# A change to a kernel

A Trainium2 kernel in raw Bass for eight cores. Each change is traced through the code before it is run; then its result is given, and at the end why.

## The inputs

From the reference program:

~~~python
D_MODEL = 1024
BATCH = 32
SEQ = 256
DEPTH = 4
DEC_BATCH = 4
DEC_SEQ = 2048
PAST_LEN = 256
GRID_W = 64
N_MIXERS = 3
D_FF = 4 * D_MODEL
D_RNN = D_MODEL
LRU_BLOCK = 256
N_LRU_BLOCKS = D_RNN // LRU_BLOCK
LRU_CONV_W = 4
LRU_C = 8.0
CONF_CONV_W = 31
NA_HEAD_DIM = 64
NA_HEADS = D_MODEL // NA_HEAD_DIM
NA_WIN_ROWS = 8
NA_WIN_COLS = 16
Q_BLOCK = 128
ATT_SCALE = NA_HEAD_DIM ** -0.5
EPS = 1e-6
N_LRU_LAYERS = (DEPTH + 2) // 3
N_CONV_LAYERS = (DEPTH + 1) // 3
N_NA_LAYERS = DEPTH // 3
F32 = jnp.float32
def setup_inputs(seed: int = 0) -> dict:
    key = jax.random.key(seed)
    ks = iter(jax.random.split(key, 48))
    def nrm(shape, s):
        return jax.random.normal(next(ks), shape, F32) * s
    d = D_MODEL
    u = jax.random.uniform(next(ks), (N_LRU_LAYERS, 2, D_RNN), F32, 0.9, 0.999)
    a_base = u ** (1.0 / LRU_C)
    lru_lambda = jnp.log(a_base) - jnp.log1p(-a_base)
    return {
        'x_prompt': nrm((BATCH, SEQ, d), 1.0),
        'x_sample': nrm((DEC_BATCH, DEC_SEQ, d), 1.0),
        'state_lru': nrm((DEC_BATCH, N_LRU_LAYERS, 2, D_RNN), 0.5),
        'cache_k': nrm((DEC_BATCH, N_NA_LAYERS, PAST_LEN, NA_HEADS, NA_HEAD_DIM), 1.0),
        'cache_v': nrm((DEC_BATCH, N_NA_LAYERS, PAST_LEN, NA_HEADS, NA_HEAD_DIM), 1.0),
        'c': nrm((DEC_BATCH, d), 1.0),
        'c_ctx': nrm((d,), 1.0),
        'w_mod': nrm((DEPTH, d, 6 * d), 0.5 * d ** -0.5),
        'b_mod': nrm((DEPTH, 6 * d), 0.02),
        'w_ff1': nrm((DEPTH, d, D_FF), d ** -0.5),
        'w_ff2': nrm((DEPTH, D_FF, d), D_FF ** -0.5),
        'lru_w_in': nrm((N_LRU_LAYERS, d, 2 * D_RNN), d ** -0.5),
        'lru_conv_w': nrm((N_LRU_LAYERS, LRU_CONV_W, D_RNN), LRU_CONV_W ** -0.5),
        'lru_conv_b': nrm((N_LRU_LAYERS, D_RNN), 0.02),
        'lru_w_a': nrm((N_LRU_LAYERS, 2, N_LRU_BLOCKS, LRU_BLOCK, LRU_BLOCK), LRU_BLOCK ** -0.5),
        'lru_b_a': nrm((N_LRU_LAYERS, 2, D_RNN), 0.02),
        'lru_w_x': nrm((N_LRU_LAYERS, 2, N_LRU_BLOCKS, LRU_BLOCK, LRU_BLOCK), LRU_BLOCK ** -0.5),
        'lru_b_x': nrm((N_LRU_LAYERS, 2, D_RNN), 0.02),
        'lru_lambda': lru_lambda,
        'lru_w_out': nrm((N_LRU_LAYERS, D_RNN, d), D_RNN ** -0.5),
        'conf_w_pw1': nrm((N_CONV_LAYERS, d, 2 * d), d ** -0.5),
        'conf_b_pw1': nrm((N_CONV_LAYERS, 2 * d), 0.02),
        'conf_dw_w': nrm((N_CONV_LAYERS, CONF_CONV_W, d), CONF_CONV_W ** -0.5),
        'conf_dw_b': nrm((N_CONV_LAYERS, d), 0.02),
        'conf_ln_g': 1.0 + nrm((N_CONV_LAYERS, d), 0.02),
        'conf_ln_b': nrm((N_CONV_LAYERS, d), 0.02),
        'conf_w_pw2': nrm((N_CONV_LAYERS, d, d), d ** -0.5),
        'conf_b_pw2': nrm((N_CONV_LAYERS, d), 0.02),
        'na_w_qkv': nrm((N_NA_LAYERS, d, 3 * d), d ** -0.5),
        'na_w_o': nrm((N_NA_LAYERS, d, d), d ** -0.5),
        'na_rpb': nrm((N_NA_LAYERS, NA_HEADS, 2 * NA_WIN_ROWS - 1, 2 * NA_WIN_COLS - 1), 0.1),
        'final_g': 1.0 + nrm((d,), 0.02),
    }
~~~

## The kernel

This version passes the check below. Parts that the changes do not touch are left out, as marked.

~~~python
import numpy as np
from contextlib import ExitStack
import concourse.bass as bass
import concourse.mybir as mybir
from concourse.bass_utils import run_bass_kernel_spmd
F32 = mybir.dt.float32
BF16 = mybir.dt.bfloat16
ALU = mybir.AluOpType
AF = mybir.ActivationFunctionType
T = 2048
D = 1024
NCH = 8
TB = 512
NTB = 4
# ... lines 15 to 19 left out
def _smalls_layout():
# ... lines 21 to 45 left out
    add('one', 8)
    return off, cur
SM_OFF, SM_N = _smalls_layout()
def _fm(v):
    v = np.asarray(v, np.float32)
    lead = v.shape[:-1]
    a = v.reshape(lead + (8, 128))
# ... lines 53 to 59 stand in the diff
        self.engine = engine
        self.held = {}
    def wait_ge(self, sem, value):
        if value > self.held.get(sem.name, 0):
            self.engine.wait_ge(sem, value)
            self.held[sem.name] = value
# ... lines 66 to 85 left out
ITEMS = att_items()
NIT = len(ITEMS)
LOOK = 4
LOC = [0]
for it_ in ITEMS:
# ... lines 91 to 97 stand in the diff
                tiles += [('lin', l // 3, n), ('lax', l // 3, n), ('lout', l // 3, n)]
        elif l % 3 == 1:
            tiles += [('pw1', 0, g) for g in range(4)]
            tiles += [('diag', 0, c) for c in range(NCH)]
            tiles += [('pw2', 0, hf) for hf in range(2)]
        else:
# ... lines 104 to 115 stand in the diff
TILE_DMAS = {'lin': 2, 'lax': 4, 'qk': 2, 'pw1': 2, 'diag': 0}
TILE_READY = []
slot_dmas = [0] * 4
for n_, t_ in enumerate(TILES):
    slot_dmas[n_ % 4] += TILE_DMAS.get(t_[0], 1)
    TILE_READY.append(16 * slot_dmas[n_ % 4])
def build_program():
    nc = bass.Bass("TRN2", target_bir_lowering=False)
    def din(name, shape):
        return nc.dram_tensor(name, list(shape), F32, kind="ExternalInput").ap()
    def dout(name, shape):
        return nc.dram_tensor(name, list(shape), F32, kind="ExternalOutput").ap()
    xin = din('xin', [D, T])
    smalls_d = din('smalls', [128, SM_N])
    w_mod = din('w_mod', [4, D, 6 * D])
# ... lines 131 to 148 left out
    with es:
        def sb(name, shape, dt):
            return es.enter_context(nc.sbuf_tensor(name, list(shape), dt))
        xT = sb('xT', [128, NCH, T], F32)
        h = sb('h', [128, NCH, T], BF16)
        wr = [sb('wr%d' % i, [128, 4096], BF16) for i in range(4)]
        sm = sb('smalls_sb', [128, SM_N], F32)
        mod = sb('mod', [128, 4, 48], F32)
        ones = sb('ones', [128, 128], BF16)
        scb = sb('scb', [128, 8], BF16)
        stt = sb('stt', [128, 256], F32)
        cch = sb('cch', [128, 2, 32], F32)
        scr = sb('scr', [128, 18752], F32)
# ... lines 162 to 168 stand in the diff
        s_sty = [sem('st_y%d' % i) for i in range(4)]
# ... lines 170 to 177 stand in the diff
        s_stt, s_ly, s_lres = sem('stt'), sem('ly'), sem('lres')
        s_pw1, s_sg, s_zp, s_dg, s_dw, s_zc = sem('pw1'), sem('sg'), sem('zp'), sem('dg'), sem('dw'), sem('zc')
        s_zst, s_cst, s_cln, s_csq = sem('zst'), sem('cst'), sem('cln'), sem('csq')
        s_t1, s_zs, s_pw2, s_ctm, s_cres = sem('t1'), sem('zs'), sem('pw2'), sem('ctm'), sem('cres')
        s_ninit, s_qkv, s_qev, s_kev, s_kt = sem('ninit'), sem('qkv'), sem('qev'), sem('kev'), sem('kt')
        s_vev, s_va, s_S, s_ts, s_exp = sem('vev'), sem('va'), sem('S'), sem('ts'), sem('exp')
        s_pv, s_on, s_tr, s_ot, s_no, s_nres = sem('pv'), sem('on'), sem('tr'), sem('ot'), sem('no'), sem('nres')
        s_out = sem('out')
        def S(name, idx=None):
            o, n = SM_OFF[name]
            if idx is None:
                return sm[:, o:o + n]
            return sm[:, o + idx:o + idx + 1]
        def scr_f32(off, n):
            return scr[:, off:off + n]
        def scr_bf16(off, n):
            return scr[:, off:off + n // 2].bitcast(BF16)
        def xs(c, tb):
            return xT[:, c, tb * TB:(tb + 1) * TB]
        m_ap = S('m', 0)
        eps_ap = S('eps', 0)
        one_ap = S('one', 0)
        def n_f1(l, g, tb, c):
            return ((l * NG + g) * NTB + tb) * G + c + 1
        def n_f2(l, g, tb, oc):
            return ((l * NG + g) * NTB + tb) * NCH + oc + 1
# ... lines 204 to 206 left out
            return run * 80 + pos + 1
        def n_qkv(c, k):
# ... lines 209 to 220 stand in the diff
                return s_lmm, n_lmm(l * 4 + k, 79)
            if kind == 'pw1':
                return s_pw1, (k + 1) * 16
            if kind == 'diag':
                return s_dw, (k + 1) * 4
            if kind == 'pw2':
                return s_pw2, (k + 1) * 16
            if kind == 'wo':
                return s_no, (k + 1) * 16
            return s_qkv, n_qkv(2 * k + 1, 11)
        def tile_ready(n):
# ... lines 232 to 243 stand in the diff
        yb = scr[:, 10288:10288 + 2048].bitcast(BF16).rearrange("p (c n) -> p c n", c=2)
        lC = scr[:, 12336:12336 + 2048]
        Hd = [scr[:, 14384:14384 + 2048], scr[:, 16432:16432 + 2048]]
        HT = T // 2
# ... lines 248 to 283 left out
        bars = {}
        for l in range(LAYERS):
            bars[l, 'norm1'] = len(bars) + 1
            if l % 3 == 1:
# ... lines 288 to 295 stand in the diff
        def lru_dst(buf, d, hs, tb):
            if d == 0:
                o_ = (tb - 2 * hs) * TB
                return buf[:, o_:o_ + TB]
            hi = T - 1 - tb * TB - hs * HT
            lo = hi - TB
            return buf[:, hi:lo:-1] if lo >= 0 else buf[:, hi::-1]
        def lru_tbs(d, hs):
            return [2 * hs, 2 * hs + 1] if d == 0 else [2 * (1 - hs) + 1, 2 * (1 - hs)]
# ... lines 305 to 325 stand in the diff
                        w.wait_ge(s_lres, (run - 1) * 32 + (pos + 72 - 48) + 1)
                elif pos < 56:
# ... lines 328 to 330 left out
                return ps[:, pos % 8, :]
            def lru(l, j):
                for n in range(4):
# ... lines 334 to 338 left out
                    for cc in range(2):
                        for tb in range(NTB):
                            bank = lru_bank(run, cc * 4 + tb)
                            for k in range(NCH):
                                mm = pe.matmul(bank, win[:, k, 256 + cc * 128:256 + (cc + 1) * 128],
# ... lines 344 to 430 left out
            def attention(l):
# ... lines 432 to 498 left out
                for hf in range(2):
                    wo = wtile(('wo', 0, hf))[:, 0:4096].rearrange("p (k n) -> p k n", k=8)
                    w.wait_ge(*tile_ready(TILE_AT['wo', 0, hf]))
                    w.wait_ge(s_ot, 8 * 16)
                    for tb in range(NTB):
                        for o4 in range(4):
# ... lines 505 to 507 left out
                            for k in range(NCH):
                                mm = pe.matmul(ps[:, i % 4, :], wo[:, k, o4 * 128:(o4 + 1) * 128],
# ... lines 510 to 549 stand in the diff
                elif l % 3 == 1:
                    conf(l)
# ... lines 552 to 583 stand in the diff
                    run = j * 4 + n
# ... lines 585 to 595 left out
                    for co in range(2):
# ... lines 597 to 602 left out
                        for d in range(2):
                            idx = (j * 2 + d) * 8 + ch
                            for hs in range(2):
                                q = ((run * 2 + co) * 2 + d) * 2 + hs
                                Ah, Bh, Ch = Aset[q % 2], Bset[q % 2], Cset[q % 2]
# ... lines 608 to 613 stand in the diff
                                        act.activation(out=lru_dst(buf, d, hs, tb), in_=ps[:, pos % 8, :], func=AF.Sigmoid,
# ... lines 615 to 626 stand in the diff
                            act.activation(out=lC[:, tb * TB:(tb + 1) * TB], in_=ps[:, pos % 8, :],
                                           func=AF.Gelu_apprx_tanh).then_inc(s_lev, 1)
                            pos += 1
# ... lines 630 to 635 stand in the diff
                        w.wait_ge(s_pw1, 2 * i + 2)
                        if i >= 2:
                            w.wait_ge(s_zp, ((i - 2) // 4) * 8 + (i - 2) % 4 + 1)
                        act.activation(out=sg[i % 2], in_=ps[:, (2 * i + 1) % 8, :], func=AF.Sigmoid,
                                       bias=sm[:, ob1 + 8 + c:ob1 + 9 + c]).then_inc(s_sg, 1)
                barrier(act, w, l, 'glu')
                for c in range(NCH):
                    for tb in range(NTB):
                        i = c * 4 + tb
                        w.wait_ge(s_dw, i + 1)
                        act.activation(out=zc(c)[:, tb * TB:(tb + 1) * TB], in_=ps[:, i % 8, :], func=AF.Identity,
                                       bias=sm[:, odb + c:odb + c + 1]).then_inc(s_zc, 1)
                barrier(act, w, l, 'dw')
                for tb in range(NTB):
                    if tb:
                        w.wait_ge(s_cst, 2 * tb)
                    for c in range(NCH):
                        act.activation(out=zcb[:, c, :], in_=zc(c)[:, tb * TB:(tb + 1) * TB],
                                       func=AF.Copy).then_inc(s_zst, 1)
# ... lines 655 to 661 stand in the diff
                                       bias=sm[:, olb + c:olb + c + 1],
# ... lines 663 to 668 stand in the diff
                        w.wait_ge(s_ninit, 6)
                        w.wait_ge(s_S, c * NIT)
                        for hh in range(2):
                            act.activation(out=QTm[64 * hh:64 * hh + 64, hh, tb * TB:(tb + 1) * TB],
                                           in_=ps[64 * hh:64 * hh + 64, tb, :], func=AF.Identity,
                                           scale=0.125).then_inc(s_qev, 1)
# ... lines 675 to 689 left out
                    for n in range(NIT):
                        i, hh, ci, nchk, kind, jk, sl, cbi = ITEMS[n]
# ... lines 692 to 694 left out
                        if kind == 'loc':
                            w.wait_ge(s_ts, c * NLOC + LOC[n + 1])
                            act.activation(out=PT[n % 6], in_=tS[n % 3], func=AF.Exp, bias=cb).then_inc(s_exp, 1)
                        else:
# ... lines 699 to 723 stand in the diff
                elif l % 3 == 1:
                    conf(l)
# ... lines 726 to 768 stand in the diff
                for n in range(4):
                    run = j * 4 + n
                    for cc in range(2):
# ... lines 772 to 778 left out
                        dve.tensor_scalar(out=recp[:, cc, 1:8, 0:1], in0=recp[:, cc, 0:7, 256:257], scalar1=m_ap,
                                          scalar2=None, op0=ALU.mult).then_inc(s_lpad, 1)
# ... lines 781 to 901 left out
            def attention(l):
# ... lines 903 to 911 left out
                for c in range(NCH):
# ... lines 913 to 924 left out
                    for n in range(NIT + LOOK):
# ... lines 926 to 932 left out
                        if n >= LOOK:
                            i, hh, ci, nchk, kind, jk, sl, cbi = ITEMS[n - LOOK]
                            if ci == nchk - 1:
# ... lines 936 to 945 left out
                                if hh == 1:
                                    w.wait_ge(s_tr, c * 16 + i + 1)
                                    dve.tensor_copy(out=oT[:, c, i * 128:(i + 1) * 128],
                                                    in_=ps[:, 7, 0:64].bitcast(BF16)).then_inc(s_ot, 1)
                for hf in range(2):
                    for tb in range(NTB):
                        for o4 in range(4):
                            oc = hf * 4 + o4
                            i = (hf * 4 + tb) * 4 + o4
                            w.wait_ge(s_no, i + 1)
                            dve.scalar_tensor_tensor(out=xs(oc, tb), in0=ps[:, i % 4, :],
                                                     scalar=mod[:, l, 16 + oc:17 + oc], in1=xs(oc, tb), op0=ALU.mult,
                                                     op1=ALU.add).then_inc(s_nres, 1)
                for i in range(2):
# ... lines 960 to 974 stand in the diff
                            v = n_f2(l, g, tb, oc)
# ... lines 976 to 986 stand in the diff
            dve.tensor_scalar(out=cch[:, 1, :], in0=cch[:, 0, :], scalar1=-16.0, scalar2=None,
# ... lines 988 to 997 stand in the diff
                elif l % 3 == 1:
                    conf(l)
# ... lines 1000 to 1010 stand in the diff
                if n >= len(TILES):
                    return
                kind, l, k = TILES[n]
                if kind == 'diag':
                    return
                slot = wr[n % 4]
                k8 = slot[:, 0:4096].rearrange("p (k n) -> p k n", k=8)
# ... lines 1018 to 1020 left out
                    w.wait_ge(*tile_done(n - 4))
# ... lines 1022 to 1030 stand in the diff
                elif kind == 'lin':
                    pool.dma_start(out=k8[:, :, 0:256], in_=rows(lru_w_in[l, :, k * 256:(k + 1) * 256])).then_inc(s, 16)
                    pool.dma_start(out=k8[:, :, 256:512],
                                   in_=rows(lru_w_in[l, :, D + k * 256:D + (k + 1) * 256])).then_inc(s, 16)
                elif kind == 'lax':
                    m4 = slot[:, 0:2048].rearrange("p (k m n) -> p k m n", k=2, m=4)
                    for d in range(2):
                        pool.dma_start(out=m4[:, :, 2 * d, :], in_=rows(lru_w_a[l, d, k])).then_inc(s, 16)
                        pool.dma_start(out=m4[:, :, 2 * d + 1, :], in_=rows(lru_w_x[l, d, k])).then_inc(s, 16)
                elif kind == 'lout':
                    pool.dma_start(out=k2, in_=rows(lru_w_out[l, k * 256:(k + 1) * 256, :])).then_inc(s, 16)
                elif kind == 'pw1':
                    pool.dma_start(out=k8[:, :, 0:256], in_=rows(conf_w_pw1[0, :, k * 256:(k + 1) * 256])).then_inc(s, 16)
                    pool.dma_start(out=k8[:, :, 256:512],
                                   in_=rows(conf_w_pw1[0, :, D + k * 256:D + (k + 1) * 256])).then_inc(s, 16)
                elif kind == 'pw2':
                    pool.dma_start(out=k8, in_=rows(conf_w_pw2[0, :, k * 512:(k + 1) * 512])).then_inc(s, 16)
                elif kind == 'qk':
                    pool.dma_start(out=k8[:, :, 0:256], in_=rows(na_w_qkv[0, :, k * 256:(k + 1) * 256])).then_inc(s, 16)
                    pool.dma_start(out=k8[:, :, 256:512],
                                   in_=rows(na_w_qkv[0, :, D + k * 256:D + (k + 1) * 256])).then_inc(s, 16)
                elif kind == 'v':
                    v8 = slot[:, 0:2048].rearrange("p (k n) -> p k n", k=8)
# ... lines 1054 to 1062 stand in the diff
            for c in range(NCH):
                if c:
# ... lines 1065 to 1081 stand in the diff
                for tb in range(NTB):
                    i = c * 4 + tb
                    w.wait_ge(s_kev, i + 1)
                    sp.dma_start(out=kv[:, c, tb * TB:(tb + 1) * TB], in_=kst[i % 2]).then_inc(s_stk[i % 2], 16)
# ... lines 1086 to 1226 left out
~~~

## The check

Each version is built for the chip and then run in the instruction-level simulator with its race detector on. The run must end, and the outputs must be finite and agree with the reference within bounds. A version can fail by a data race, a semaphore race, a deadlock, NaN or inf, wrong values, a read of memory that it has not written, or a refusal by the build. The simulator fills memory that was never written with NaN and refuses most reads of bytes that still belong to an earlier tile.

## Change 1, to the kernel above

~~~diff
--- before.py
+++ after.py
@@ -53,7 +53,7 @@
     a = np.moveaxis(a, -1, 0)
     return np.ascontiguousarray(a).reshape(128, -1)
 LAYERS = 4
-G = 4
+G = 8
 NG = DFF // (G * 128)
 class Waits:
     def __init__(self, engine):
@@ -91,7 +91,7 @@
     LOC.append(LOC[-1] + (it_[4] == 'loc'))
 NLOC = LOC[-1]
 def weight_tiles():
-    tiles = [('mod', 0, cg) for cg in range(12)]
+    tiles = []
     for l in range(LAYERS):
         if l % 3 == 0:
             for n in range(4):
@@ -104,12 +104,8 @@
             for cp in range(4):
                 tiles += [('qk', 0, cp), ('v', 0, cp)]
             tiles += [('wo', 0, hf) for hf in range(2)]
-        todo = list(range(12)) if l + 1 < LAYERS else []
         for g in range(NG):
-            tiles += [('ff1', l, g), ('ff2', l, g)]
-            for _ in range(2 if g % 2 == 0 else 1):
-                if todo:
-                    tiles.append(('mod', l + 1, todo.pop(0)))
+            tiles += [('ff1', l, 2 * g), ('ff1', l, 2 * g + 1), ('ff2', l, 2 * g), ('ff2', l, 2 * g + 1)]
     return tiles
 TILES = weight_tiles()
 TILE_AT = {t: n for n, t in enumerate(TILES)}
@@ -162,7 +158,9 @@
         ps = es.enter_context(nc.psum_tensor('ps', [128, 8, 512], F32))
         def sem(name):
             return es.enter_context(nc.semaphore(name))
-        s_ldx, s_lds, s_ctx, s_ldf, s_sts = sem('ld_x'), sem('ld_smalls'), sem('ld_ctx'), sem('ld_f'), sem('st_state')
+        s_ldx = [sem('ld_x%d' % i) for i in range(4)]
+        s_lds, s_ctx, s_ldf, s_sts = sem('ld_smalls'), sem('ld_ctx'), sem('ld_f'), sem('st_state')
+        s_m = [sem('w_mod%d' % i) for i in range(3)]
         s_w = [sem('w_slot%d' % i) for i in range(4)]
         s_stk = [sem('st_k%d' % i) for i in range(2)]
         s_stv = [sem('st_v%d' % i) for i in range(2)]
@@ -170,8 +168,8 @@
         s_bar = sem('barrier')
         s_ones, s_scb, s_cexp, s_cch = sem('ones'), sem('scb'), sem('cexp'), sem('cch')
         s_modmm, s_mod = sem('modmm'), sem('mod')
-        s_sq, s_stat, s_sqrt = sem('sq'), sem('stat'), sem('sqrt')
-        s_rec, s_tmp, s_h = sem('rec'), sem('tmp'), sem('h')
+        s_sq, s_stat, s_ln, s_rstd = sem('sq'), sem('stat'), sem('ln'), sem('rstd')
+        s_tmp, s_ha, s_hv = sem('tmp'), sem('h_act'), sem('h_dve')
         s_f1, s_relu, s_hid, s_f2, s_fres = sem('f1'), sem('relu'), sem('hid'), sem('f2'), sem('fres')
         s_lmm, s_lev, s_lpad, s_lconv = sem('lmm'), sem('lev'), sem('lpad'), sem('lconv')
         s_xfb, s_lexp, s_lbx, s_scan = sem('xfb'), sem('lexp'), sem('lbx'), sem('scan')
@@ -209,12 +207,10 @@
             return c * 12 + k + 1
         def tile_done(n):
             kind, l, k = TILES[n]
-            if kind == 'mod':
-                return s_modmm, l * 12 + k + 1
             if kind == 'ff1':
-                return s_f1, n_f1(l, k, NTB - 1, G - 1)
+                return s_f1, n_f1(l, k // 2, NTB - 1, G - 1)
             if kind == 'ff2':
-                return s_f2, n_f2(l, k, NTB - 1, NCH - 1)
+                return s_f2, n_f2(l, k // 2, NTB - 1, NCH - 1)
             if kind == 'lin' or kind == 'lax':
                 return s_lmm, n_lmm(l * 4 + k, 47)
             if kind == 'lout':
@@ -232,12 +228,12 @@
             return s_w[n % 4], TILE_READY[n]
         def wtile(t):
             return wr[TILE_AT[t] % 4]
-        sq = scr_bf16(0, 8 * 512).rearrange("p (c n) -> p c n", c=8)
-        rstd = scr_f32(2048, 512)
-        tmps = [scr_f32(2560, 512), scr_f32(3072, 512)]
-        stg = [scr_f32(4096 + 512 * i, 512) for i in range(4)]
         hid = scr_bf16(0, G * T).rearrange("p (c n) -> p c n", c=G)
-        rl = [scr_f32(4096, 512), scr_f32(4608, 512)]
+        rl = [scr_f32(8192 + 512 * i, 512) for i in range(3)]
+        rstd = [scr_f32(9728 + 512 * i, 512) for i in range(2)]
+        tmps = [scr_f32(10752 + 512 * i, 512) for i in range(3)]
+        wm = [scr_bf16(12288 + 2048 * i, 4096).rearrange("p (k n) -> p k n", k=8) for i in range(3)]
+        stg = [scr_f32(12288 + 512 * i, 512) for i in range(4)]
         recp = scr[:, 0:2 * 8 * 259].rearrange("p (c s w) -> p c s w", c=2, s=8)
         xf = scr[:, 4144:4144 + 4096].rearrange("p (c n) -> p c n", c=2)
         xfb = scr[:, 8240:8240 + 2048].bitcast(BF16).rearrange("p (c n) -> p c n", c=2)
@@ -288,8 +284,6 @@
                 bars[l, 'glu'] = len(bars) + 1
                 bars[l, 'dw'] = len(bars) + 1
             bars[l, 'mix'] = len(bars) + 1
-            bars[l, 'norm2'] = len(bars) + 1
-            bars[l, 'ffn'] = len(bars) + 1
         def barrier(e, w, l, name):
             e.drain().then_inc(s_bar, 1)
             w.wait_ge(s_bar, 3 * bars[l, name])
@@ -305,21 +299,23 @@
         def tensor_program(pe):
             w = Waits(pe)
             def mod_tile(l, cg):
-                n = TILE_AT['mod', l, cg]
-                w.wait_ge(*tile_ready(n))
-                wt = wr[n % 4][:, 0:4096].rearrange("p (k n) -> p k n", k=8)
+                n = l * 12 + cg
+                w.wait_ge(s_m[n % 3], 16 * (n // 3 + 1))
+                w.wait_ge(s_mod, 5 * l + (2 if l == 0 and cg >= 4 else 0))
                 for j in range(4):
                     col = cg * 4 + j
                     for k in range(8):
-                        mm = pe.matmul(ps[:, 7, col:col + 1], wt[:, k, j * 128:(j + 1) * 128], scb[:, k:k + 1],
+                        mm = pe.matmul(ps[:, 7, col:col + 1], wm[n % 3][:, k, j * 128:(j + 1) * 128], scb[:, k:k + 1],
                                        start=(k == 0), stop=(k == 7))
                 mm.then_inc(s_modmm, 1)
-            def stats(r):
-                for tb in range(NTB):
-                    for c in range(NCH):
-                        w.wait_ge(s_sq, (r * NTB + tb) * NCH + c + 1)
-                        mm = pe.matmul(ps[:, tb, :], ones[:], sq[:, c, :], start=(c == 0), stop=(c == NCH - 1))
-                    mm.then_inc(s_stat, 1)
+            def stats(r, tb):
+                i = r * NTB + tb
+                w.wait_ge(s_ln, i)
+                for c in range(NCH):
+                    w.wait_ge(s_sq, i * NCH + c + 1)
+                    mm = pe.matmul(ps[:, 6, :], ones[:], h[:, c, tb * TB:(tb + 1) * TB], start=(c == 0),
+                                   stop=(c == NCH - 1))
+                mm.then_inc(s_stat, 1)
             def lru_bank(run, pos):
                 if pos < 8:
                     if run % 4:
@@ -510,40 +506,51 @@
                                                oT[:, k, tb * TB:(tb + 1) * TB], start=(k == 0), stop=(k == NCH - 1))
                             mm.then_inc(s_no, 1)
             def mlp(l):
-                todo = list(range(12)) if l + 1 < LAYERS else []
+                r = 2 * l + 1
+                stats(r, 0)
+                stats(r, 1)
                 for g in range(NG):
-                    w1 = wtile(('ff1', l, g))[:, 0:4096].rearrange("p (k n) -> p k n", k=8)
-                    w2 = wtile(('ff2', l, g))[:, 0:4096].rearrange("p (k n) -> p k n", k=4)
-                    w.wait_ge(*tile_ready(TILE_AT['ff1', l, g]))
-                    for tb in range(NTB):
+                    w1 = [wtile(('ff1', l, 2 * g + i))[:, 0:4096].rearrange("p (k n) -> p k n", k=8) for i in range(2)]
+                    w2 = [wtile(('ff2', l, 2 * g + i))[:, 0:4096].rearrange("p (k n) -> p k n", k=4) for i in range(2)]
+                    for tb in range(NTB):
+                        w.wait_ge(s_ha, (r * NTB + tb + 1) * 4)
+                        w.wait_ge(s_hv, (r * NTB + tb + 1) * 4)
                         for c in range(G):
                             v = n_f1(l, g, tb, c)
+                            w.wait_ge(*tile_ready(TILE_AT['ff1', l, 2 * g + c // 4]))
                             if v > 3:
                                 w.wait_ge(s_relu, v - 3)
                             for k in range(NCH):
-                                mm = pe.matmul(ps[:, (v - 1) % 3, :], w1[:, k, c * 128:(c + 1) * 128],
+                                mm = pe.matmul(ps[:, (v - 1) % 3, :], w1[c // 4][:, k, (c % 4) * 128:(c % 4 + 1) * 128],
                                                h[:, k, tb * TB:(tb + 1) * TB], start=(k == 0), stop=(k == NCH - 1))
                             mm.then_inc(s_f1, 1)
-                    w.wait_ge(*tile_ready(TILE_AT['ff2', l, g]))
+                        if g == 0 and tb + 2 < NTB:
+                            stats(r, tb + 2)
+                        if l + 1 < LAYERS and g < 3:
+                            mod_tile(l + 1, 4 * g + tb)
                     for tb in range(NTB):
                         w.wait_ge(s_hid, n_f1(l, g, tb, G - 1))
                         for oc in range(NCH):
                             v = n_f2(l, g, tb, oc)
-                            if v > 4:
-                                w.wait_ge(s_fres, v - 4)
+                            if v > 3:
+                                w.wait_ge(s_fres, v - 3)
                             for k in range(G):
-                                mm = pe.matmul(ps[:, 3 + (v - 1) % 4, :], w2[:, k, oc * 128:(oc + 1) * 128],
+                                w.wait_ge(*tile_ready(TILE_AT['ff2', l, 2 * g + k // 4]))
+                                mm = pe.matmul(ps[:, 3 + (v - 1) % 3, :], w2[k // 4][:, k % 4, oc * 128:(oc + 1) * 128],
                                                hid[:, k, tb * TB:(tb + 1) * TB], start=(k == 0), stop=(k == G - 1))
                             mm.then_inc(s_f2, 1)
-                    for _ in range(2 if g % 2 == 0 else 1):
-                        if todo:
-                            mod_tile(l + 1, todo.pop(0))
+                            if g == NG - 1 and tb and oc == 3:
+                                stats(r + 1, tb - 1)
+                stats(r + 1, NTB - 1)
             w.wait_ge(s_scb, 1)
             w.wait_ge(s_ones, 1)
-            for cg in range(12):
+            for cg in range(4):
                 mod_tile(0, cg)
+            for tb in range(NTB):
+                stats(0, tb)
+                for cg in range(4 + 2 * tb, 6 + 2 * tb):
+                    mod_tile(0, cg)
             for l in range(LAYERS):
-                stats(2 * l)
                 barrier(pe, w, l, 'norm1')
                 if l % 3 == 0:
                     lru(l, l // 3)
@@ -552,32 +559,38 @@
                 else:
                     attention(l)
                 barrier(pe, w, l, 'mix')
-                stats(2 * l + 1)
-                barrier(pe, w, l, 'norm2')
                 mlp(l)
-                barrier(pe, w, l, 'ffn')
-            stats(2 * LAYERS)
         def scalar_program(act):
             w = Waits(act)
-            def rms(r, tb):
-                for c in range(NCH):
-                    if tb:
-                        w.wait_ge(s_stat, r * NTB + tb)
-                    act.activation(out=sq[:, c, :], in_=xs(c, tb), func=AF.Square).then_inc(s_sq, 1)
-                w.wait_ge(s_stat, r * NTB + tb + 1)
-                if tb:
-                    w.wait_ge(s_tmp, (r * NTB + tb) * NCH)
-                act.activation(out=rstd, in_=ps[:, tb, :], func=AF.Sqrt, bias=eps_ap, scale=1.0 / D).then_inc(s_sqrt, 1)
-            def norm(r, l, a):
-                w.wait_ge(s_mod, (l + 1) * 3)
-                for tb in range(NTB):
-                    rms(r, tb)
-                    for c in range(NCH):
-                        i = (r * NTB + tb) * NCH + c
-                        w.wait_ge(s_tmp, i + 1)
-                        act.activation(out=h[:, c, tb * TB:(tb + 1) * TB], in_=tmps[c % 2], func=AF.Identity,
-                                       bias=mod[:, l, a + c:a + c + 1],
-                                       scale=mod[:, l, a + 8 + c:a + 9 + c]).then_inc(s_h, 1)
+            loaded = []
+            def table(name):
+                if loaded[-1:] != [name]:
+                    act.preload_act_table_set(name)
+                    loaded.append(name)
+            def square(r, tb, c):
+                if r == 0:
+                    w.wait_ge(s_ldx[tb], 16)
+                elif r % 2 == 0:
+                    w.wait_ge(s_fres, n_f2(r // 2 - 1, NG - 1, tb, c))
+                act.activation(out=h[:, c, tb * TB:(tb + 1) * TB], in_=xs(c, tb), func=AF.Square).then_inc(s_sq, 1)
+            def root(r, tb):
+                i = r * NTB + tb
+                table('natural_log_exp_and_others')
+                w.wait_ge(s_stat, i + 1)
+                if i >= 2:
+                    w.wait_ge(s_tmp, (i - 1) * NCH)
+                act.activation(out=rstd[tb % 2], in_=ps[:, 6, :], func=AF.Ln, bias=eps_ap,
+                               scale=1.0 / D).then_inc(s_ln, 1)
+                w.wait_ge(s_ln, i + 1)
+                act.activation(out=rstd[tb % 2], in_=rstd[tb % 2], func=AF.Exp, scale=-0.5).then_inc(s_rstd, 1)
+            def shift(r, tb, c):
+                i = (r * NTB + tb) * NCH + c
+                l, a = r // 2, 24 * (r % 2)
+                w.wait_ge(s_mod, 5 * l + (2 if r == 0 else 5))
+                w.wait_ge(s_tmp, i + 1)
+                act.activation(out=h[:, c, tb * TB:(tb + 1) * TB], in_=tmps[i % 3], func=AF.Identity,
+                               bias=mod[:, l, a + c:a + c + 1],
+                               scale=mod[:, l, a + 8 + c:a + 9 + c]).then_inc(s_ha, 1)
             def lru(l, j):
                 oba, obx = SM_OFF['lru_ba'][0], SM_OFF['lru_bx'][0]
                 for n in range(4):
@@ -608,6 +621,7 @@
                                 w.wait_ge(s_lconv, (run + 1) * 8)
                                 if q >= 2:
                                     w.wait_ge(s_scan, q - 1)
+                                table('sigmoid_and_others')
                                 for buf, bo in ((Ah, oba), (Bh, obx)):
                                     for tb in lru_tbs(d, hs):
                                         w.wait_ge(s_lmm, n_lmm(run, pos))
@@ -615,12 +629,15 @@
                                                        bias=sm[:, bo + idx:bo + idx + 1]).then_inc(s_lev, 1)
                                         pos += 1
                                 w.wait_ge(s_lev, n_lev(run, pos - 1))
+                                table('exp_and_others')
                                 act.activation(out=Ch, in_=Ah, func=AF.Exp,
                                                scale=cch[:, 1, idx:idx + 1]).then_inc(s_lexp, 1)
                                 act.activation(out=Ah, in_=Ah, func=AF.Exp,
                                                scale=cch[:, 0, idx:idx + 1]).then_inc(s_lexp, 1)
                                 w.wait_ge(s_lexp, q * 3 + 2)
+                                table('sqrt_and_others')
                                 act.activation(out=Ch, in_=Ch, func=AF.Sqrt, bias=one_ap, scale=-1.0).then_inc(s_lexp, 1)
+                        table('gelu_apprx_tanh_and_others')
                         w.wait_ge(s_lbx, ((run * 2 + co) + 1) * 12)
                         for tb in range(NTB):
                             w.wait_ge(s_lmm, n_lmm(run, pos))
@@ -630,6 +647,7 @@
             def conf(l):
                 ob1, odb = SM_OFF['cf_b1'][0], SM_OFF['cf_db'][0]
                 olg, olb = SM_OFF['cf_lg'][0], SM_OFF['cf_lb'][0]
+                table('sigmoid_and_others')
                 for c in range(NCH):
                     for tb in range(NTB):
                         i = c * 4 + tb
@@ -655,7 +673,9 @@
                         act.activation(out=sqz[:, c, :], in_=zc(c)[:, tb * TB:(tb + 1) * TB],
                                        func=AF.Square).then_inc(s_zst, 1)
                     w.wait_ge(s_cln, tb * 4 + 3)
+                    table('sqrt_and_others')
                     act.activation(out=crstd, in_=crstd, func=AF.Sqrt, bias=eps_ap).then_inc(s_csq, 1)
+                    table('silu_and_others')
                     for c in range(NCH):
                         w.wait_ge(s_t1, (tb * 8 + c) * 2 + 2)
                         act.activation(out=zs(c)[:, tb * TB:(tb + 1) * TB], in_=ct1[c % 2], func=AF.Silu,
@@ -663,6 +683,7 @@
                                        scale=sm[:, olg + c:olg + c + 1]).then_inc(s_zs, 1)
             def attention(l):
                 ocb = SM_OFF['colb'][0]
+                table('exp_and_others')
                 for c in range(NCH):
                     for tb in range(NTB):
                         w.wait_ge(s_qkv, n_qkv(c, tb))
@@ -699,25 +720,58 @@
                             w.wait_ge(s_S, c * NIT + n + 1)
                             act.activation(out=PT[n % 6], in_=ps[:, n % 5, 0:128], func=AF.Exp, bias=cb).then_inc(s_exp, 1)
             def mlp(l):
+                r = 2 * l + 1
+                for c in range(NCH):
+                    square(r, 0, c)
+                root(r, 0)
+                for c in range(NCH):
+                    square(r, 1, c)
+                    if c % 2 == 0:
+                        shift(r, 0, c)
+                root(r, 1)
                 for g in range(NG):
                     for tb in range(NTB):
                         for c in range(G):
                             v = n_f1(l, g, tb, c)
+                            if g == 0 and tb + 1 < NTB and c % 2 == 0:
+                                shift(r, tb + 1, c)
                             w.wait_ge(s_f1, v)
-                            if v > 2:
-                                w.wait_ge(s_hid, v - 2)
-                            act.activation(out=rl[(v - 1) % 2], in_=ps[:, (v - 1) % 3, :],
+                            if v > 3:
+                                w.wait_ge(s_hid, v - 3)
+                            act.activation(out=rl[(v - 1) % 3], in_=ps[:, (v - 1) % 3, :],
                                            func=AF.Relu).then_inc(s_relu, 1)
+                            if g == 0 and tb + 2 < NTB:
+                                square(r, tb + 2, c)
+                        if g == 0 and tb + 2 < NTB:
+                            root(r, tb + 2)
+                r = 2 * l + 2
+                for tb in range(NTB):
+                    for c in range(NCH):
+                        square(r, tb, c)
+                        if tb and c == 3:
+                            root(r, tb - 1)
+                        if tb and c >= 4 and l + 1 < LAYERS:
+                            shift(r, tb - 1, 2 * (c - 4))
+                root(r, NTB - 1)
+                if l + 1 < LAYERS:
+                    for c in range(0, NCH, 2):
+                        shift(r, NTB - 1, c)
             o, n = SM_OFF['lru_lam']
             w.wait_ge(s_lds, 16)
+            table('silu_and_others')
             act.activation(out=scb[:], in_=S('cond'), func=AF.Silu).then_inc(s_scb, 1)
+            table('natural_log_exp_and_others')
             act.activation(out=cch[:, 0, :], in_=sm[:, o:o + n], func=AF.Exp, scale=-1.0).then_inc(s_cexp, 1)
             w.wait_ge(s_cexp, 1)
             act.activation(out=cch[:, 0, :], in_=cch[:, 0, :], func=AF.Ln, bias=one_ap).then_inc(s_cexp, 1)
-            w.wait_ge(s_ldx, 16 * NCH)
             w.wait_ge(s_cch, 2)
+            for tb in range(NTB):
+                for c in range(NCH):
+                    square(0, tb, c)
+                root(0, tb)
+                for c in range(0, NCH, 2):
+                    shift(0, tb, c)
             for l in range(LAYERS):
-                norm(2 * l, l, 0)
                 barrier(act, w, l, 'norm1')
                 if l % 3 == 0:
                     lru(l, l // 3)
@@ -726,43 +780,42 @@
                 else:
                     attention(l)
                 barrier(act, w, l, 'mix')
-                norm(2 * l + 1, l, 24)
-                barrier(act, w, l, 'norm2')
                 mlp(l)
-                barrier(act, w, l, 'ffn')
-            r = 2 * LAYERS
-            for tb in range(NTB):
-                rms(r, tb)
-                for c in range(NCH):
-                    i = tb * NCH + c
-                    w.wait_ge(s_tmp, r * NTB * NCH + i + 1)
-                    if i >= 4:
-                        w.wait_ge(s_sty[i % 4], 16 * (i // 4))
-                    act.activation(out=stg[i % 4], in_=tmps[c % 2], func=AF.Identity,
-                                   scale=S('fin_g', c)).then_inc(s_out, 1)
         def vector_program(dve):
             w = Waits(dve)
-            def mod_finish(l):
-                o = SM_OFF['bmod'][0]
-                w.wait_ge(s_modmm, (l + 1) * 12)
-                dve.tensor_tensor(out=mod[:, l, :], in0=ps[:, 7, 0:48], in1=sm[:, o + l * 48:o + (l + 1) * 48],
+            def mod_finish(l, lo, hi, scale):
+                o = SM_OFF['bmod'][0] + l * 48
+                dve.tensor_tensor(out=mod[:, l, lo:hi], in0=ps[:, 7, lo:hi], in1=sm[:, o + lo:o + hi],
                                   op=ALU.add).then_inc(s_mod, 1)
-                w.wait_ge(s_mod, l * 3 + 1)
-                for a in (8, 32):
+                w.wait_ge(s_mod, 5 * l + (1 if lo == 0 else 3))
+                for a in scale:
                     dve.tensor_scalar(out=mod[:, l, a:a + 8], in0=mod[:, l, a:a + 8], scalar1=1.0, scalar2=None,
                                       op0=ALU.add).then_inc(s_mod, 1)
-            def norm(r):
-                for tb in range(NTB):
-                    w.wait_ge(s_sqrt, r * NTB + tb + 1)
-                    dve.reciprocal(out=rstd, in_=rstd).then_inc(s_rec, 1)
-                    for c in range(NCH):
-                        i = (r * NTB + tb) * NCH + c
-                        w.wait_ge(s_rec, r * NTB + tb + 1)
-                        if r < 2 * LAYERS:
-                            w.wait_ge(s_h, i - 1) if i >= 2 else None
-                        elif i - r * NTB * NCH >= 2:
-                            w.wait_ge(s_out, i - r * NTB * NCH - 1)
-                        dve.tensor_tensor(out=tmps[c % 2], in0=xs(c, tb), in1=rstd, op=ALU.mult).then_inc(s_tmp, 1)
+            def times_root(r, tb, c):
+                i = (r * NTB + tb) * NCH + c
+                w.wait_ge(s_rstd, r * NTB + tb + 1)
+                if i >= 3:
+                    n = i - 3
+                    if n % 2 == 0:
+                        w.wait_ge(s_ha, n // 2 + 1)
+                    else:
+                        w.wait_ge(s_hv, n // 2 + 1)
+                dve.tensor_tensor(out=tmps[i % 3], in0=xs(c, tb), in1=rstd[tb % 2], op=ALU.mult).then_inc(s_tmp, 1)
+                if c % 2:
+                    l, a = r // 2, 24 * (r % 2)
+                    w.wait_ge(s_mod, 5 * l + (2 if r == 0 else 5))
+                    w.wait_ge(s_tmp, i + 1)
+                    dve.tensor_scalar(out=h[:, c, tb * TB:(tb + 1) * TB], in0=tmps[i % 3],
+                                      scalar1=mod[:, l, a + 8 + c:a + 9 + c], scalar2=mod[:, l, a + c:a + c + 1],
+                                      op0=ALU.mult, op1=ALU.add).then_inc(s_hv, 1)
+            def final(tb, c):
+                n = tb * NCH + c
+                w.wait_ge(s_rstd, 2 * LAYERS * NTB + tb + 1)
+                if n >= 4:
+                    w.wait_ge(s_sty[n % 4], 16 * (n // 4))
+                o = SM_OFF['fin_g'][0]
+                dve.scalar_tensor_tensor(out=stg[n % 4], in0=xs(c, tb), scalar=sm[:, o + c:o + c + 1],
+                                         in1=rstd[tb % 2], op0=ALU.mult, op1=ALU.mult).then_inc(s_out, 1)
             def lru(l, j):
                 ocw, ocb = SM_OFF['lru_cw'][0], SM_OFF['lru_cb'][0]
                 oh0 = SM_OFF['h0'][0]
@@ -960,15 +1013,22 @@
                     w.wait_ge(s_stk[i], 16 * 16)
                     w.wait_ge(s_stv[i], 64 * 16)
             def mlp(l):
+                r = 2 * l + 1
+                for c in range(NCH):
+                    times_root(r, 0, c)
                 for g in range(NG):
+                    if g == NG - 1 and l + 1 < LAYERS:
+                        w.wait_ge(s_modmm, (l + 2) * 12)
+                        mod_finish(l + 1, 0, 16, (8,))
+                        mod_finish(l + 1, 16, 48, (32,))
                     for tb in range(NTB):
                         for c in range(G):
                             v = n_f1(l, g, tb, c)
+                            if g == 0 and tb + 1 < NTB:
+                                times_root(r, tb + 1, c)
                             w.wait_ge(s_relu, v)
-                            if g:
-                                w.wait_ge(s_f2, n_f2(l, g - 1, tb, NCH - 1))
-                            r = rl[(v - 1) % 2]
-                            dve.tensor_tensor(out=hid[:, c, tb * TB:(tb + 1) * TB], in0=r, in1=r,
+                            q = rl[(v - 1) % 3]
+                            dve.tensor_tensor(out=hid[:, c, tb * TB:(tb + 1) * TB], in0=q, in1=q,
                                               op=ALU.mult).then_inc(s_hid, 1)
                     for tb in range(NTB):
                         for oc in range(NCH):
@@ -976,11 +1036,20 @@
                             w.wait_ge(s_f2, v)
                             if g:
                                 w.wait_ge(s_fres, v - 32)
-                            dve.scalar_tensor_tensor(out=xs(oc, tb), in0=ps[:, 3 + (v - 1) % 4, :],
+                            dve.scalar_tensor_tensor(out=xs(oc, tb), in0=ps[:, 3 + (v - 1) % 3, :],
                                                      scalar=mod[:, l, 40 + oc:41 + oc], in1=xs(oc, tb), op0=ALU.mult,
                                                      op1=ALU.add).then_inc(s_fres, 1)
-                if l + 1 < LAYERS:
-                    mod_finish(l + 1)
+                            if g == NG - 1 and tb and oc >= 4:
+                                for c in (2 * (oc - 4), 2 * (oc - 4) + 1):
+                                    if l + 1 < LAYERS:
+                                        times_root(r + 1, tb - 1, c)
+                                    else:
+                                        final(tb - 1, c)
+                for c in range(NCH):
+                    if l + 1 < LAYERS:
+                        times_root(r + 1, NTB - 1, c)
+                    else:
+                        final(NTB - 1, c)
             dve.memset(ones[:], 1.0).then_inc(s_ones, 1)
             w.wait_ge(s_lds, 16)
             w.wait_ge(s_cexp, 2)
@@ -988,10 +1057,14 @@
                               op0=ALU.mult).then_inc(s_cch, 1)
             dve.tensor_scalar(out=cch[:, 0, :], in0=cch[:, 0, :], scalar1=-8.0, scalar2=None,
                               op0=ALU.mult).then_inc(s_cch, 1)
-            mod_finish(0)
-            w.wait_ge(s_ldx, 16 * NCH)
+            w.wait_ge(s_modmm, 4)
+            mod_finish(0, 0, 16, (8,))
+            for tb in range(NTB):
+                for c in range(NCH):
+                    times_root(0, tb, c)
+            w.wait_ge(s_modmm, 12)
+            mod_finish(0, 16, 48, (32,))
             for l in range(LAYERS):
-                norm(2 * l)
                 barrier(dve, w, l, 'norm1')
                 if l % 3 == 0:
                     lru(l, l // 3)
@@ -1000,11 +1073,7 @@
                 else:
                     attention(l)
                 barrier(dve, w, l, 'mix')
-                norm(2 * l + 1)
-                barrier(dve, w, l, 'norm2')
                 mlp(l)
-                barrier(dve, w, l, 'ffn')
-            norm(2 * LAYERS)
         def gpsimd_program(pool):
             w = Waits(pool)
             def load_tile(n):
@@ -1022,9 +1091,7 @@
                 s = s_w[n % 4]
                 def rows(ap):
                     return ap.rearrange("(k p) n -> p k n", p=128)
-                if kind == 'mod':
-                    pool.dma_start(out=k8, in_=rows(w_mod[l, :, k * 512:(k + 1) * 512])).then_inc(s, 16)
-                elif kind == 'ff1':
+                if kind == 'ff1':
                     pool.dma_start(out=k8, in_=rows(w_ff1[l, :, k * 512:(k + 1) * 512])).then_inc(s, 16)
                 elif kind == 'ff2':
                     pool.dma_start(out=k4, in_=rows(w_ff2[l, k * 512:(k + 1) * 512, :])).then_inc(s, 16)
@@ -1054,9 +1121,38 @@
                     pool.dma_start(out=v8, in_=rows(na_w_qkv[0, :, 2 * D + k * 256:2 * D + (k + 1) * 256])).then_inc(s, 16)
                 elif kind == 'wo':
                     pool.dma_start(out=k8, in_=rows(na_w_o[0, :, k * 512:(k + 1) * 512])).then_inc(s, 16)
+            def load_mod(l, cg):
+                n = l * 12 + cg
+                if n >= 3:
+                    w.wait_ge(s_modmm, n - 2)
+                pool.dma_start(out=wm[n % 3], in_=w_mod[l, :, cg * 512:(cg + 1) * 512].rearrange(
+                    "(k p) n -> p k n", p=128)).then_inc(s_m[n % 3], 16)
+            def load_mixer(l):
+                for n in range(TILE_AT['ff1', l, 0]):
+                    if l == 0 or n > TILE_AT['ff2', l - 1, 2 * NG - 1]:
+                        load_tile(n)
+            def load_mlp(l):
+                n = TILE_AT['ff1', l, 0]
+                for g in range(NG):
+                    load_tile(n + 4 * g)
+                    load_tile(n + 4 * g + 1)
+                    if l + 1 < LAYERS and g < 3:
+                        if g == 0:
+                            w.wait_ge(s_bar, 3 * bars[l, 'mix'])
+                        for i in range(3):
+                            load_mod(l + 1, 4 * g + i)
+                    load_tile(n + 4 * g + 2)
+                    load_tile(n + 4 * g + 3)
+                    if l + 1 < LAYERS and g < 3:
+                        load_mod(l + 1, 4 * g + 3)
+            for cg in range(12):
+                load_mod(0, cg)
+            for l in range(2):
+                load_mixer(l)
+                load_mlp(l)
             na0 = TILE_AT['qk', 0, 0]
-            for n in range(na0 + 4):
-                load_tile(n)
+            for n in range(4):
+                load_tile(na0 + n)
             w.wait_ge(s_bar, 3 * bars[2, 'norm1'])
             pool.dma_start(out=ctxK, in_=ctxk_d.rearrange("(c p) n -> p c n", p=128)).then_inc(s_ctx, 16)
             pool.dma_start(out=ctxVtmp, in_=ctxv_d.rearrange("(t p) f -> p t f", p=128)).then_inc(s_ctx, 16)
@@ -1065,17 +1161,21 @@
                     w.wait_ge(s_ts, c * NLOC)
                 pool.dma_start(out=scr[:, 12304:13456].bitcast(BF16).rearrange("p (a n) -> p a n", a=2),
                                in_=fbias[c].rearrange("p (a n) -> p a n", a=2)).then_inc(s_ldf, 16)
-                if c % 2:
+                if c in (1, 3):
                     load_tile(na0 + 4 + c - 1)
                     load_tile(na0 + 4 + c)
-            for n in range(na0 + 12, len(TILES)):
-                load_tile(n)
+                if c == 5:
+                    load_tile(na0 + 8)
+                    load_tile(na0 + 9)
+            load_mlp(2)
+            load_mixer(3)
+            load_mlp(3)
         def sync_program(sp):
             w = Waits(sp)
             xv = xin.rearrange("(c p) t -> p c t", p=128)
-            for c in range(NCH):
-                sp.dma_start(out=xT[:, c, :], in_=xv[:, c, :]).then_inc(s_ldx, 16)
             sp.dma_start(out=sm[:], in_=smalls_d[:, :]).then_inc(s_lds, 16)
+            for tb in range(NTB):
+                sp.dma_start(out=xT[:, :, tb * TB:(tb + 1) * TB], in_=xv[:, :, tb * TB:(tb + 1) * TB]).then_inc(s_ldx[tb], 16)
             kv = k_out.rearrange("(c p) t -> p c t", p=128)
             vv = v_out.rearrange("(t p) f -> p t f", p=128)
             for c in range(NCH):
~~~

### Trace

1. The diff, hunk by hunk.
 - `G = 8`: NG becomes 4, hid 8 chunks wide.
 - `weight_tiles`: mod tiles leave the ring; ff1, ff1, ff2, ff2 per g.
 - Semaphores: `s_ldx` a list of 4, `s_m` of 3, new `s_ln`, `s_rstd`, `s_ha`, `s_hv`.
 - `tile_done`: k // 2 for ff1 and ff2.
 - Scratch: rl, rstd, tmps, wm and stg at new offsets; sq is gone, its data goes into h.
 - Barriers norm2 and ffn removed.
 - PE: `mod_tile` from wm into bank 7, `stats` into bank 6, mlp with banks 0-2 and 3-5.
 - ACT: `table`, `square`, `root` (Ln, Exp), `shift`; table calls in the mixers.
 - DVE: `mod_finish` with column ranges, `times_root`, `final`, mlp interleaved.
 - Pool: `load_mod`, `load_mixer`, `load_mlp`, attention tile loads at c = 1, 3, 5.
 - SP: smalls first, then x by token block.

2. Scratch layout. hid is 8*2048 bf16, 8192 words: 0 to 8192. rl 8192-9728, rstd 9728-10752, tmps 10752-12288, wm 12288-18432, below 18752. stg 12288-14336 overlaps wm. Can `final` write stg while wm is live? `final` runs only at l = 3, where no `load_mod` is issued, and the layer 3 mod matmuls were on PE before later barriers. Disjoint in time.

3. Startup, PE. Four mod tiles, cg 0-3, use n = 0..3, with s_m[n % 3] >= 16*(n//3+1): slot 0 at 16, 16, 16, then slot 0 at 32. Pool's `load_mod(0,3)` waits s_modmm >= 1, which cg 0 provides. `stats(0,0)` waits s_ln >= 0 and s_sq 1..8. ACT's `square` waits s_ldx[0] >= 16, one DMA per semaphore. `stats(0,1)` waits s_ln >= 1, posted by the Ln that read bank 6. Is the square in h overwritten before PE reads it? shift and the DVE write to h follow s_tmp, which follows s_rstd, s_ln and s_stat, so PE has finished. This closes.

4. rstd and tmps rotation. Ln for i = 2 writes rstd[0] and waits s_tmp >= 8, all readers of i = 0. The in-place Exp waits s_ln >= i+1. tmps[i % 3] at i = 3 waits for consumer 0 on s_ha >= 1, at i = 4 for consumer 1 on s_hv >= 1, at i = 5 for consumer 2 on s_ha >= 2. The wait at odd c on s_tmp >= i+1 covers the same-engine read after write. All ordered.

5. Bank 7 at startup. DVE waits s_modmm >= 4 and runs `mod_finish(0, 0, 16, (8,))`, reading columns 0-15. Does PE write bank 7 meanwhile? `w.wait_ge(s_mod, 5 * l + (2 if l == 0 and cg >= 4 else 0))` holds cg 4 until s_mod >= 2. Increments: tensor_tensor posts 1, and the single pass of `for a in scale` posts 2. So cg 4 starts after the read. ACT's shift and DVE's odd write for r = 0 also wait for 2, which is met.

6. The s_mod count for the whole of layer 0. DVE later runs `w.wait_ge(s_modmm, 12)` and `mod_finish(0, 16, 48, (32,))`. Its tensor_tensor posts 3; the inner wait `5 * l + (1 if lo == 0 else 3)` asks for 3 and is met. The loop over `(32,)` is one pass and posts 4. The total for layer 0 is therefore 4. The removed form made one tensor_tensor and two scale adds, 3 per layer, and its waits used `(l + 1) * 3` and `l * 3 + 1`, consistent with that. The new waits use a stride of 5 per layer, so a fifth increment is needed.

7. Is a fifth increment posted anywhere before it is needed? The printed places that post to s_mod are the two `then_inc(s_mod, 1)` lines in `mod_finish`, on DVE. Its calls are the two at startup and the two in mlp under `if g == NG - 1 and l + 1 < LAYERS`. The left-out DVE lines are mixer code; nothing printed there posts to s_mod, and the counts of the passing form leave no sign of another poster.

8. The first wait above 4. Startup norm, r = 0, needs only 2. The norm1 barrier of layer 0 takes 3 drains and is reached by all of PE, ACT and DVE; PE's `stats(0, 3)` and mod tiles up to cg 11 need at most 2. The lru mixer and the mix barrier use no s_mod in the printed lines. Then mlp(0), r = 1: DVE runs `times_root(1, 0, 0)`, with i = 32, waiting s_rstd >= 5 (ACT's root(1,0), fed by PE's stats(1,0)) and, with n = 29, s_hv >= 15, already 16. It posts s_tmp = 33. At c = 1, n = 30 asks for s_ha >= 16, already met; DVE writes tmps, then reaches `w.wait_ge(s_mod, 5 * l + (2 if r == 0 else 5))` with l = 0: s_mod >= 5, against a value of 4.

9. Who could release it? DVE is the only poster and is itself blocked; its next `mod_finish` stands in the g = 3 branch behind this wait. ACT meets the same wait in `shift(1, 0, 0)` after `square(1, 1, 0)`. PE waits for s_sq in stats(1,1), or for s_ha in the ff1 loop. Pool waits on s_f1 or s_modmm progress. No engine can move, in any schedule.

10. Could the DVE wait be skipped by `Waits`? `held` for s_mod on DVE is at most 3, from the inner wait of step 6, so the wait for 5 is emitted. ACT's held value is 2, so it is emitted there too.

11. Remaining places, briefly. Attention loads na0+4..na0+9 match 8 qk/v tiles and 2 wo tiles. The ring order ff1, ff1, ff2, ff2 fills four slots, each 4096 bf16 wide. Removing the s_f2 wait before hid writes at g > 0: relu at g, tb comes after PE has run past all f2 matmuls of g-1, since PE issues in order and the Trainium skill's TensorE page states that matmuls complete in program order. `bars` drops two names per layer, and PE, ACT and DVE each dropped the same barrier calls, so the counts stay consistent. Rows of `load_mod` are fp32 to bf16 casts issued from the Pool queue, which the skill's DMA page requires for casts.

12. Weighing. The startup hazards checked close on printed waits. The s_mod count of 4 against a wait of 5 in the first mlp is certain and stands before any output is stored. The forecast is a run that stops in layer 0 at the norm before the MLP, with DVE and ACT waiting on s_mod for ever.

Verdict before the run: it deadlocks (chance of passing: 3 in 100).

### Result

The version deadlocked.

~~~text
DeadlockException: Deadlock detected!
simulate(): machine quiescent with 5 timeline(s) still parked — deadlock:
  Core 0: DVE waits for an instruction of its own.
  Core 0: DVE is stuck at I-35594 (EventSemaphore, just before kernel.py:808): mod (Sem129) is 4 and must be >= 5. DVE I-36139 (TensorTensor, kernel.py:788) would add 1, but comes 545 instructions after this wait, on the same engine; 11 more instructions would add to it.
  Core 0: SP is stuck at I-45748 (EventSemaphore, just before kernel.py:1185): kev (Sem171) is 0 and must be >= 1. ACT I-27320 (Activation, kernel.py:702) would add 1, but comes 1471 instructions after I-25849, where ACT is stuck; 31 more instructions would add to it.
  Core 0: PL is stuck at I-45493 (EventSemaphore, just before kernel.py:1128): modmm (Sem128) is 12 and must be >= 13. PE I-2037 (Matmult, kernel.py:308) would add 1, but comes 137 instructions after I-1900, where PE is stuck; 35 more instructions would add to it.
  Core 0: ACT is stuck at I-25849 (EventSemaphore, just before kernel.py:591): mod (Sem129) is 4 and must be >= 5. DVE I-36139 (TensorTensor, kernel.py:788) would add 1, but comes 545 instructions after I-35594, where DVE is stuck; 11 more instructions would add to it.
  Core 0: PE is stuck at I-1900 (EventSemaphore, just before kernel.py:316): sq (Sem130) is 41 and must be >= 42. ACT I-25852 (Activation, kernel.py:575) would add 1, but comes 3 instructions after I-25849, where ACT is stuck; 246 more instructions would add to it.
~~~

## Trying a fix

Steps 6 and 8 found this: `mod` is 4, DVE and ACT need 5. The waits need a stride and total of 4. Same slip in `root`: for r = 8, `final` posts `s_out`, leaving `s_tmp` at 256 against a wait for 264; wait on `s_out` there.

~~~diff
--- before.py
+++ after.py
@@ -302,5 +302,5 @@
                 n = l * 12 + cg
                 w.wait_ge(s_m[n % 3], 16 * (n // 3 + 1))
-                w.wait_ge(s_mod, 5 * l + (2 if l == 0 and cg >= 4 else 0))
+                w.wait_ge(s_mod, 4 * l + (2 if l == 0 and cg >= 4 else 0))
                 for j in range(4):
                     col = cg * 4 + j
@@ -579,5 +579,8 @@
                 w.wait_ge(s_stat, i + 1)
                 if i >= 2:
-                    w.wait_ge(s_tmp, (i - 1) * NCH)
+                    if r == 2 * LAYERS and tb >= 2:
+                        w.wait_ge(s_out, (tb - 1) * NCH)
+                    else:
+                        w.wait_ge(s_tmp, (i - 1) * NCH)
                 act.activation(out=rstd[tb % 2], in_=ps[:, 6, :], func=AF.Ln, bias=eps_ap,
                                scale=1.0 / D).then_inc(s_ln, 1)
@@ -587,5 +590,5 @@
                 i = (r * NTB + tb) * NCH + c
                 l, a = r // 2, 24 * (r % 2)
-                w.wait_ge(s_mod, 5 * l + (2 if r == 0 else 5))
+                w.wait_ge(s_mod, 4 * l + (2 if r == 0 else 4))
                 w.wait_ge(s_tmp, i + 1)
                 act.activation(out=h[:, c, tb * TB:(tb + 1) * TB], in_=tmps[i % 3], func=AF.Identity,
@@ -788,5 +791,5 @@
                 dve.tensor_tensor(out=mod[:, l, lo:hi], in0=ps[:, 7, lo:hi], in1=sm[:, o + lo:o + hi],
                                   op=ALU.add).then_inc(s_mod, 1)
-                w.wait_ge(s_mod, 5 * l + (1 if lo == 0 else 3))
+                w.wait_ge(s_mod, 4 * l + (1 if lo == 0 else 3))
                 for a in scale:
                     dve.tensor_scalar(out=mod[:, l, a:a + 8], in0=mod[:, l, a:a + 8], scalar1=1.0, scalar2=None,
@@ -804,5 +807,5 @@
                 if c % 2:
                     l, a = r // 2, 24 * (r % 2)
-                    w.wait_ge(s_mod, 5 * l + (2 if r == 0 else 5))
+                    w.wait_ge(s_mod, 4 * l + (2 if r == 0 else 4))
                     w.wait_ge(s_tmp, i + 1)
                     dve.tensor_scalar(out=h[:, c, tb * TB:(tb + 1) * TB], in0=tmps[i % 3],
~~~

Each layer posts 4 to `s_mod`, so the waits become 4 * l plus 1, 2, 3 or 4, and layer 3 ends at 16. In the last norm `s_out` 8 and 16 release the two `rstd` buffers; DVE posts both before it needs the third and fourth root. Left-out mixer lines, the new table loads and the removed barriers could still hide a fault, but the printed orderings close, so passing is likelier than not. Chance of passing: 80 in 100.

The patched version passed the check.

The run confirms that stride 4 for `s_mod` and the `s_out` wait together let the program end with correct outputs. Neither correction was run alone, so neither is proven separately, and the patched version was not run on a chip. It cures the fault and gives up no part of the change. The forecast's "4 * l plus 1, 2, 3 or 4" omits `mod_tile`, whose wait can be plain `4 * l`.

## Why change 1 failed

The rule comes from the code: a wait must not ask for more than can be posted without first passing that wait. Before the change, three posts per layer matched `(l + 1) * 3` and `l * 3 + 1`.

The later fault in `root` has its own rule: a wait for a buffer's readers must rest on a post that comes after those readers and that can still arrive, most simply the one that the readers themselves make. The removed final norm still posted `s_tmp`; `final` does not.

A chip would hang too; the Trainium skill's hang page names unsatisfiable semaphore waits as a cause.

The trace in hindsight. Steps 6 to 8 decided it and hold. Two steps are false.

Step 4: "All ordered." For r = 8 the Ln at tb = 2 (i = 34) has no `s_tmp` post to release it, because `final` is the reader of `rstd` there. The patched version waits on `s_out` instead.

Step 11: "Attention loads na0+4..na0+9 match 8 qk/v tiles and 2 wo tiles". That range holds six tiles, 4 qk/v and 2 wo; the other four are loaded before it.

Step 3's "slot 0 at 16, 16, 16" is worded loosely: the first three waits are on slots 0, 1 and 2, at 16 each.

Step 7 rested partly on left-out mixer lines. The message supports it: 12 adds are still to come, one by DVE's I-36139 and 11 whose engine it does not name, which matches the four posts of `mod_finish` for each of the three later layers. Step 12's "before any output is stored" also leans on left-out lines and stays open.

To carry over. When a change splits a producer into calls that post a different number of increments, sum the posts per layer and compare that sum with the stride in every wait. When the last round consumes through another function, check which semaphore that function posts.
